# A change to a kernel

A Trainium2 kernel in raw Bass. Each change is traced through the code before it is run; then its result is given, and at the end why.

## The inputs

From the reference program:

~~~python
D_MODEL = 1024
BATCH = 1
SEQ = 256
DEPTH = 2
CHUNK = 64
Q_BLOCK = 128
HEAD_DIM = 64
ROPE_DIM = HEAD_DIM // 4
ROPE_THETA = 500000.0
RMS_EPS = 1e-6
A_HEADS = D_MODEL // (2 * HEAD_DIM)
A_WIDTH = A_HEADS * HEAD_DIM
B_HEADS = D_MODEL // (4 * HEAD_DIM)
B_QK_WIDTH = B_HEADS * 2 * HEAD_DIM
B_VDIM = 2 * HEAD_DIM
B_WIDTH = B_HEADS * B_VDIM
C_WIDTH = D_MODEL // 2
CONV_W = 3
D_HEADS = D_MODEL // (2 * HEAD_DIM)
D_WIDTH = D_HEADS * HEAD_DIM
D_LEFT_CHUNKS = 8
D_BAND = (D_LEFT_CHUNKS + 1) * CHUNK
REL_CLIP = 128
X_HEADS = 4
X_HEAD_DIM = D_MODEL // X_HEADS
N_MEM = 256
D_FF = 2816
N_EVEN = (DEPTH + 1) // 2
N_ODD = DEPTH // 2
EVEN_SIZES = (A_WIDTH, A_WIDTH, A_WIDTH, A_HEADS, B_QK_WIDTH, B_QK_WIDTH, B_WIDTH)
ODD_SIZES = (C_WIDTH, C_WIDTH, C_WIDTH, D_WIDTH, D_WIDTH, D_WIDTH)
EVEN_IN = 3 * A_WIDTH + A_HEADS + 2 * B_QK_WIDTH + B_WIDTH
ODD_IN = 3 * C_WIDTH + 3 * D_WIDTH
EVEN_MIX = A_WIDTH + B_WIDTH
ODD_MIX = C_WIDTH + D_WIDTH
RET_HEADS = 4
def setup_inputs(seed=0):
    out = dict(first_inputs(seed))
    for name, value in second_inputs(seed + 1).items():
        if name != "x":
            out[name + "_2"] = value
    return out
def setup_inputs(seed=0):
    import zlib
    import numpy as np
    out = dict(_drawn_inputs(seed))
    spreads = {}
    factors = {'odd_qk_gains': 8.0,
     'x_qk_gains': 4.244,
     'gla_b_a_2': 17.194,
     'ffn_post_norm_2': 2.785,
     'ffn_pre_norm_2': 3.062,
     'gla_w_a2_2': 2.703,
     'mix_norm_2': 2.764}
    for name, (base, spread) in spreads.items():
        noise = np.random.default_rng([zlib.crc32(name.encode()), seed]).standard_normal(out[name].shape)
        drawn = base * np.exp(spread * noise) if base else spread * noise
        out[name] = jnp.asarray(drawn.astype(out[name].dtype))
    for name, factor in factors.items():
        out[name] = (out[name] * factor).astype(out[name].dtype)
    return out
~~~

## The kernel

This version passes the check below. Parts that the changes do not touch are left out, as marked.

~~~python
from collections import namedtuple
from contextlib import ExitStack
import numpy as np
import concourse.bass as bass
from concourse import mybir
F32 = mybir.dt.float32
F32R = mybir.dt.float32r
I32 = mybir.dt.int32
ALU = mybir.AluOpType
ACT = mybir.ActivationFunctionType
AX = mybir.AxisListType
P = 128
T = 256
D = 1024
KB = D // P
FF = 2816
HB = FF // P
CW = 256
# ... lines 19 to 24 stand in the diff
BANKS = 4
class Stages:
    pass
class Progress:
    def __init__(self):
        self.split = self.evac = self.chain = 0
        self.sums = self.at = None
# ... lines 32 to 42 left out
Unit = namedtuple("Unit", "raw half k0 nk first last out mode src need slot free held")
# ... lines 44 to 47 left out
def gain_columns():
    at, n = {}, 0
    for name, width in ([(f"ln{l}{j}", 8) for l in range(2) for j in range(5)]
# ... lines 51 to 54 left out
        n += width
    return at, n
def plan_stream(io):
    loads, units, outs, lin = [], [], [], {}
    slot, holder = 0, [None] * RING
    def add(name, chunks, rows, mode, src, need, frees=lambda c: OTHER, width=CW, row0=0, turn=0):
        nonlocal slot
        u0, o0, halves = len(units), len(outs), width // P
        for c, (w, col) in enumerate(chunks):
            if mode == "T" and slot % 2:
                slot = (slot + 1) % RING
            for k0 in range(row0, rows, 8):
                nk = min(8, rows - k0)
                top = (k0 + turn) % KB if turn else k0
                loads.append((w[top * P:(top + nk) * P, col:col + width].rearrange("(k p) n -> p k n", p=P), nk, width))
                for half in range(halves):
                    out = o0 + halves * c + half
                    first, last = k0 == row0, k0 + nk == rows
# ... lines 73 to 79 left out
                    slot = (slot + 1) % RING
        lin[name] = Linear(u0, len(units), o0, len(outs))
    def cols(w, c0, n):
# ... lines 83 to 90 left out
        for name, c0, width in parts:
# ... lines 92 to 139 left out
def build(nc, io, out):
    loads, units, outs, lin = plan_stream(io)
    GC, NG = gain_columns()
    freed, count = [], [0, 0, 0]
    for _, kind in outs:
# ... lines 145 to 157 left out
    with ExitStack() as ctx:
        def sb(name, shape, dt=F32):
            return ctx.enter_context(nc.sbuf_tensor(name, shape, dt))
        def sem(name):
            return ctx.enter_context(nc.semaphore(name))
        x = sb("x", [P, KB, T])
        before_normed = sb("before_normed", [P, 16])
        hn_hi = sb("hn_hi", [P, KB, T], F32R)
        hn_lo = sb("hn_lo", [P, KB, T], F32R)
        mn_hi = sb("mn_hi", [P, KB, T], F32R)
        mn_lo = sb("mn_lo", [P, KB, T], F32R)
        raw = sb("raw", [P, RING, 8, CW])
        before_weights = sb("before_weights", [P, 16])
        w_hi = sb("w_hi", [P, RING, 8, P], F32R)
        w_lo = sb("w_lo", [P, RING, 8, P], F32R)
        t1 = sb("t1", [P, KB, T])
        t2 = sb("t2", [P, KB, T])
        keep = sb("keep", [P, 16, T])
        prob = sb("prob", [P, 3, 2, T])
        probT = sb("probT", [P, 2, 2, T])
        gains = sb("gains", [P, NG])
        mats = sb("mats", [P, 7, P])
        colc = sb("colc", [P, 4])
# ... lines 181 to 185 left out
        pos = sb("pos", [P, T], I32)
# ... lines 187 to 189 left out
        ident, ones, ones64, perm_rope, perm_ret = (mats[:, i, :] for i in range(5))
        key_before = mats[:, 5, 0:64]
        eps_col, rope_freq = colc[:, 0:1], colc[:, 1:2]
        acc = ctx.enter_context(nc.psum_tensor("acc", [P, BANKS, 512], F32))
        wide = ctx.enter_context(nc.psum_tensor("wide", [P, 4, 512], F32))
        raw_in = [sem(f"raw_in{i}") for i in range(RING)]
        w_hi_ready, w_lo_ready, unit_done = sem("w_hi_ready"), sem("w_lo_ready"), sem("unit_done")
        gate_evac, out_evac = sem("gate_evac"), sem("out_evac")
        hn_hi_ready, hn_lo_ready = sem("hn_hi_ready"), sem("hn_lo_ready")
        mn_hi_ready, mn_lo_ready = sem("mn_hi_ready"), sem("mn_lo_ready")
# ... lines 200 to 206 stand in the diff
        scores, biased, expd, probs, turned, turned_copied = (
            sem("scores"), sem("biased"), sem("expd"), sem("probs"), sem("turned"), sem("turned_copied"))
        attended, att_out = sem("attended"), sem("att_out")
        masks_in, pos_in, lam_in, wa_in, tables_in = (
            sem("masks_in"), sem("pos_in"), sem("lam_in"), sem("wa_in"), sem("tables_in"))
        gate_step = sem("gate_step")
        gates_spread, gates_masked, gates_plain = sem("gates_spread"), sem("gates_masked"), sem("gates_plain")
        rope_step = sem("rope_step")
        lam_step = sem("lam_step")
        conv_done = sem("conv_done")
        ret_s, ret_p, ret_o, ret_meaned, ret_silu = sem("ret_s"), sem("ret_p"), sem("ret_o"), sem("ret_meaned"), sem("ret_silu")
        ret_squared, ret_gated, ret_sums, ret_std, ret_normed = (
            sem("ret_squared"), sem("ret_gated"), sem("ret_sums"), sem("ret_std"), sem("ret_normed"))
        gla_mm, gla_dve, gla_act = sem("gla_mm"), sem("gla_dve"), sem("gla_act")
        values_meaned, kv_done, states_done, outs_done = (
            sem("values_meaned"), sem("kv_done"), sem("states_done"), sem("outs_done"))
        outs_squared, outs_gated, outs_sums, outs_std, outs_normed = (
            sem("outs_squared"), sem("outs_gated"), sem("outs_sums"), sem("outs_std"), sem("outs_normed"))
        final_out = sem("final_out")
        inverted = sem("inverted")
        keys_sq, keys_added, keys_scaled, keys_sums, keys_std = (
            sem("keys_sq"), sem("keys_added"), sem("keys_scaled"), sem("keys_sums"), sem("keys_std"))
        query_sq, query_sums, query_std = sem("query_sq"), sem("query_sums"), sem("query_std")
        band_in, band_masked = sem("band_in"), sem("band_masked")
        memk_out = work[:, 0:8, :]
        cat = keep[:, 0:8, :]
# ... lines 233 to 395 left out
        def dest_ap(i):
            name, u = name_of[i], units[i]
# ... lines 398 to 401 left out
        def next_of(weave, done, step, steps):
            n = len(weave) * (step + 1) // steps
            return n + 1 if n < len(weave) and units[weave[n]].mode == "T" and units[weave[n]].half else n
        wants_column = [any(u.mode == "T" and u.src == "hn" and u.need == g for u in units) for g in range(14)]
        rcol = small[:, 46:48]
        r_vmean, r_gate, r_squares, r_rstd = small[:, 0:8], work[:, 24:28, :], t1[:, 0:4, :], t2[:, 0:4, :]
        g_q, g_k, g_v = work[:, 16:20, :], work[:, 20:24, :], vals(32, 8)
        g_kdec, g_kdecT = t1[:, 0:4, :], t1[:, 4:8, :]
        g_scores = prob[:, 0:2, :, :].rearrange("p s a t -> p (s a t)").rearrange("p (h n q) -> p h n q", h=4, n=4)
        carry = keep[:, 8:12, :]
        g_state = work[:, 4:16, :].rearrange("p (n h) e -> p n h e", n=3)
        g_decay, g_vmean = small[:, 0:16], small[:, 16:24]
        g_gate, g_squares, g_rstd = work[:, 24:32, :], t1[:, 0:4, :], t2[:, 4:8, :]
# ... lines 415 to 423 left out
        lam_sum, lam_exp, neg_lam = small[:, 40:42], small[:, 42:44], small[:, 44:45]
        fills = {"hn": (hn_hi, hn_lo, hn_hi_ready, hn_lo_ready), "mn": (mn_hi, mn_lo, mn_hi_ready, mn_lo_ready)}
        def forget_z(i):
            return t2[0:8, 2 + i, :]
        block = ctx.enter_context(nc.Block())
# ... lines 429 to 442 stand in the diff
            sp.wait_ge(final_out, 16 * KB // 2)
        @block.tensor
        def _(pe):
            s = Stages()
            state = Progress()
            def lead_pair(i):
                pair = [(n, units[n], w_hi[:, units[n].slot], w_lo[:, units[n].slot], out_ap(units[n].out)) for n in (i, i + 1)]
                for n, u, _, _, _ in pair:
                    wait_free(pe, u.out)
                    pe.wait_ge(w_hi_ready, n + 1)
                    pe.wait_ge(w_lo_ready, n + 1)
                for j in range(KB):
                    pe.wait_ge(hn_hi_ready, 8 * units[i].need + j + 1)
                    pe.wait_ge(hn_lo_ready, 8 * units[i].need + j + 1)
                    for n, u, wh, wl, bank in pair:
                        nc.tensor.matmul(bank, wh[:, j, :], hn_hi[:, j, :], start=j == 0, stop=False)
                        nc.tensor.matmul(bank, wh[:, j, :], hn_lo[:, j, :], start=False, stop=False)
                        mm = nc.tensor.matmul(bank, wl[:, j, :], hn_hi[:, j, :], start=False, stop=j == KB - 1)
                        if j == KB - 1:
                            mm.then_inc(unit_done, 1)
                if state.sums is not None:
                    sum_squares()
            def unit(i):
                u = units[i]
# ... lines 467 to 470 left out
                if u.first:
                    wait_free(pe, u.out)
                pe.wait_ge(w_hi_ready, i + 1)
                if u.src == "hid":
# ... lines 475 to 477 left out
                else:
                    a_hi, a_lo, r_hi, r_lo = fills[u.src]
                fresh = u.src != "hid" and (i == 0 or units[i - 1][8:10] + (units[i - 1].k0,) != u[8:10] + (u.k0,))
                if u.mode == "F":
                    wh, wl = w_hi[:, u.slot], w_lo[:, u.slot]
                    bank = out_ap(u.out)
                    for j in range(u.nk):
# ... lines 485 to 487 left out
                        nc.tensor.matmul(bank, wh[:, j, :], a_hi[:, u.k0 + j, :], start=u.first and j == 0, stop=False)
                        nc.tensor.matmul(bank, wh[:, j, :], a_lo[:, u.k0 + j, :], start=False, stop=False)
                    pe.wait_ge(w_lo_ready, i + 1)
                    for j in range(u.nk):
                        mm = nc.tensor.matmul(bank, wl[:, j, :], a_hi[:, u.k0 + j, :], start=False,
                                              stop=u.last and j == u.nk - 1)
                else:
# ... lines 495 to 497 left out
                    pair, t = u.slot - u.half, u.half
                    pe.wait_ge(w_hi_ready, i - u.half + 2)
                    pe.wait_ge(w_lo_ready, i - u.half + 2)
                    bank = out_ap(u.out).rearrange("p (s n) -> p s n", s=2)
                    for j in range(u.nk):
                        ah, al = a_hi[:, j, P * t:P * t + P], a_lo[:, j, P * t:P * t + P]
                        wh, wl = w_hi[:, pair:pair + 2, j, :], w_lo[:, pair:pair + 2, j, :]
                        nc.tensor.matmul(bank, ah, wh, start=j == 0, stop=False)
# ... lines 506 to 512 stand in the diff
                    if isinstance(i, tuple):
                        continue
                    unit(i)
                    if units[i].last:
                        state.evac = freed[units[i].out][1]
            def sum_squares():
                i, column = state.sums
                state.sums = None
                pe.wait_ge(squares_added, 7 * (i + 1))
                mm = nc.tensor.matmul(wide[:, 0, 0:T], ones, t1[:, 0, :], start=True, stop=True)
                if column:
                    for t in range(2):
                        mm = nc.tensor.matmul(wide[:, 1, 2 * t:2 * t + 2], t1[:, 0, P * t:P * t + P], ones[:, 0:2],
                                              start=True, stop=True)
                mm.then_inc(sums_done, 1)
                if not column:
# ... lines 529 to 535 stand in the diff
                sum_squares()
            def residual(c, name, scale, gain):
                take(range(lin[name].u0, lin[name].u1))
            def ffn_up(f, n, c, gain):
                l = lin[f"up{f}"]
                for j, i in enumerate(range(l.u0, l.u1)):
                    unit(i)
                    if n is not None and j == 11:
                        pe.wait_ge(squares_added, 7 * (c.norm + 1))
# ... lines 545 to 550 stand in the diff
                for b in range(nb // 2):
                    mm = nc.tensor.matmul(wide[:, b, :], m, t1[:, 2 * b:2 * b + 2, :].rearrange("p b t -> p (b t)"),
                                          start=True, stop=True)
                mm.then_inc(head_sums, 1)
                take(after)
            def rotate(c, src, perm, cs, sn, between):
# ... lines 557 to 561 left out
                for n, b in enumerate((0, 2, 1, 3)):
# ... lines 563 to 566 left out
                    mm = nc.tensor.matmul(wide[:, n, :], perm, src[:, 2 * b:2 * b + 2, :].rearrange("p b t -> p (b t)"),
# ... lines 568 to 570 left out
            def attend(c, kind, between, final):
                heads, _, values, _ = attention(kind)
# ... lines 573 to 614 left out
            def cross_attend(c, n, xq, xo):
# ... lines 616 to 621 left out
                def score(h):
                    pe.wait_ge(out_evac, freed[units[xq[2 * h + 1]].out][1])
# ... lines 624 to 691 left out
            def retention(c, half):
# ... lines 693 to 710 left out
                def sums(h):
# ... lines 712 to 714 left out
                    nc.tensor.matmul(wide[:, 3, 0:T], ones, r_squares[:, h, :], start=True, stop=True).then_inc(ret_sums, 1)
# ... lines 716 to 756 left out
            def gla_heads(c, gv, mo):
                def products(h):
                    pe.wait_ge(out_evac, freed[units[gv[2 * h + 1]].out][1])
# ... lines 760 to 784 left out
                def sums(h):
# ... lines 786 to 788 left out
                    for e in range(2):
                        mm = nc.tensor.matmul(wide[:, 3, 0:T], ones, g_squares[:, 2 * (h % 2) + e, :], start=e == 0, stop=e == 1)
                    mm.then_inc(outs_sums, 1)
                for h in range(4):
                    take(gv[2 * h:2 * h + 1])
                    if h >= 2:
                        sums(h - 2)
# ... lines 796 to 801 left out
                sums(2)
# ... lines 803 to 805 left out
                sums(3)
# ... lines 807 to 816 left out
        def _(act):
            s = Stages()
            state = Progress()
            def link(ins):
                state.chain += 1
                ins.then_inc(act_chain, 1)
# ... lines 823 to 835 stand in the diff
                        cat_split(state.at, range(*i))
                        continue
                    if units[i].last:
                        state.evac = freed[units[i].out][1]
                    if name_of[i] == "rv":
                        ret_value_means(i)
                    split_after(i)
            def ret_value_means(i):
                act.wait_ge(unit_done, i + 1)
                for e in range(2):
# ... lines 846 to 848 left out
                    nc.scalar.activation(silu_g[:, 0, 0:P], out_ap(units[i].out)[:, P * e:P * e + P], ACT.Copy, scale=1.0 / P,
                                         accum_out=r_vmean[:, n:n + 1]).then_inc(ret_meaned, 1)
            def logs():
                nc.scalar.preload_act_table_set("natural_log_exp_and_others")
            def rsqrt(out, mean_scale, sums, between):
# ... lines 854 to 884 stand in the diff
                if c.fill:
                    act.wait_ge(mn_lo_ready, 8 * c.fill)
                late = 2 if name in PARTED else 0
                for n in range(l.u0, l.u1):
                    u = units[n]
                    if n < l.u1 - max(late, 1):
                        split_after(n)
                    if u.last:
                        act.wait_ge(out_evac, freed[u.out][1])
                        if gain is not None:
                            high(u.out - l.o0, gain)
                        if n < l.u1 - late:
                            square(u.out - l.o0)
                for k in range(KB - late, KB):
                    square(k)
                split_after(l.u1 - 1)
            def ffn_up(f, n, c, gain):
                l = lin[f"up{f}"]
                if f:
                    act.wait_ge(unit_done, last_hid_reader[f - 1] + 1)
                for ch in range(FF // CW):
                    u0, m0 = l.u0 + 4 * ch, HB * f + 2 * ch
                    for h in range(2):
                        split_after(u0 + h)
                        act.wait_ge(gate_evac, m0 + h + 1)
                        nc.scalar.activation(silu_g[:, h, :], silu_g[:, h, :], ACT.Silu).then_inc(silu_done, 1)
                    for h in range(2):
                        split_after(u0 + 2 + h)
                        act.wait_ge(hid_mul, m0 + h + 1)
                        nc.scalar.activation(hid_hi[:, 2 * ch + h, :], hidf[:, h, :], ACT.Copy).then_inc(hid_hi_ready, 1)
                    if n is not None and ch == 1:
                        act.wait_ge(mem_in, 16 * (n + 1))
                        for k in range(8):
                            nc.scalar.activation(t1[:, k, :], keep[:, k, :], ACT.Square).then_inc(squares, 1)
                    if n is not None and ch == 3:
                        act.wait_ge(sums_done, c.norm + 1)
                        rsqrt(t2[:, 0, :], 1.0 / D, wide[:, 1, 0:T], t2[:, 1, :]).then_inc(std_done, 1)
                        if c.fill:
                            act.wait_ge(unit_done, last_reader["mn", c.fill - 1] + 1)
                        for k in range(8):
                            act.wait_ge(normed, 8 * n + k + 1)
                            nc.scalar.activation(mn_hi[:, k, :], t1[:, k, :], ACT.Copy).then_inc(mn_hi_ready, 1)
            def cat_split(c, blocks):
# ... lines 928 to 932 left out
                act.wait_ge(unit_done, last_reader["mn", c.fill - 1] + 1)
                for k in blocks:
                    cat_split_blocks([k])
            def cat_split_blocks(blocks):
                for k in blocks:
                    nc.scalar.activation(mn_hi[:, k, :], cat[:, k, :], ACT.Copy).then_inc(mn_hi_ready, 1)
            def head_norm(c, src, nb, per, gain, before, after):
                act.wait_ge(out_evac, state.evac)
# ... lines 941 to 947 left out
                nc.scalar.activation(t1[:, 0:nb, :], src, ACT.Square).then_inc(head_sq, 1)
# ... lines 949 to 954 left out
            def attend(c, kind, between, final):
# ... lines 956 to 965 left out
                def copy_turned(n):
# ... lines 967 to 969 left out
                    nc.scalar.activation(slot_turned(n), wide[:, 2, 0:TRI], ACT.Copy).then_inc(turned_copied, 1)
                if final and kind == "E":
                    act.wait_ge(unit_done, last_reader["mn", c.fill - 1] + 1)
# ... lines 973 to 992 left out
            def cross_attend(c, n, xq, xo):
                def square_query(h):
                    act.wait_ge(out_evac, freed[units[xq[2 * h + 1]].out][1])
# ... lines 996 to 1013 left out
                def copy_turned(h):
# ... lines 1015 to 1017 left out
                    nc.scalar.activation(probT[:, h % 2, :, :], wide[:, 2, :].rearrange("p (k q) -> p k q", k=2),
                                         ACT.Copy).then_inc(turned_copied, 1)
# ... lines 1020 to 1022 left out
                act.wait_ge(unit_done, last_reader["mn", c.fill - 1] + 1)
# ... lines 1024 to 1060 left out
            def forget_gates(c):
                act.wait_ge(gate_step, 1)
                nc.scalar.activation(forget_z(2), forget_z(1), ACT.Exp, scale=-1.0).then_inc(gate_step, 1)
                act.wait_ge(gate_step, 2)
                nc.scalar.activation(forget_z(2), forget_z(2), ACT.Ln, bias=1.0).then_inc(gate_step, 1)
            def ret_gate(c):
                act.wait_ge(out_evac, state.evac)
# ... lines 1068 to 1099 left out
            def gla_gates(between):
# ... lines 1101 to 1104 left out
                nc.scalar.activation(e, z, ACT.Exp, scale=-1.0).then_inc(gla_act, 1)
# ... lines 1106 to 1109 left out
                nc.scalar.activation(t1[:, 4:8, :], b, ACT.Exp, scale=1.0 / 16.0).then_inc(gla_act, 1)
                nc.scalar.activation(work[:, 4:8, :], b, ACT.Exp, scale=-1.0 / 16.0).then_inc(gla_act, 1)
                take(between[2:4])
                act.wait_ge(gla_dve, 3)
                nc.scalar.activation(work[:, 0:4, :], work[:, 0:4, :], ACT.Exp, scale=1.0 / 16.0).then_inc(gla_act, 1)
                last = b.rearrange("p h t -> p (h t)").rearrange("p (c j) -> p c j", j=64)[:, :, 63]
                nc.scalar.activation(g_decay, last, ACT.Exp, scale=1.0 / 16.0).then_inc(gla_act, 1)
                take(between[4:6])
            def gla_scores(between):
# ... lines 1119 to 1124 left out
                act.wait_ge(out_evac, state.evac)
                nc.scalar.activation(g_gate, g_gate, ACT.Silu).then_inc(gla_act, 1)
                logs()
            def gla_heads(c, gv, mo):
                def value_mean(i):
                    act.wait_ge(unit_done, i + 1)
# ... lines 1131 to 1144 left out
                act.wait_ge(unit_done, last_reader["mn", c.fill - 1] + 1)
# ... lines 1146 to 1174 left out
        def _(dve):
            s = Stages()
            state = Progress()
            def link(ins):
                state.chain += 1
                ins.then_inc(dve_chain, 1)
# ... lines 1181 to 1193 stand in the diff
                        cat_split(state.at, range(*i))
                        continue
                    u, name = units[i], name_of[i]
                    dve.wait_ge(unit_done, i + 1)
                    ps = out_ap(u.out)
                    if name == "af":
                        ins = nc.vector.tensor_tensor(forget_z(0), ps[0:8], rstd[0:8, 0, :], ALU.mult)
                    elif name == "ga":
                        ins = nc.vector.tensor_tensor(t2[96:128, 6, :], ps[96:128], rstd[96:128, 0, :], ALU.mult)
                    elif name in PARTIAL:
                        k = u.out - lin[name].o0
                        ins = nc.vector.tensor_tensor(x[:, k, :], x[:, k, :], ps, ALU.add)
                    elif u.src == "mn":
                        ins = nc.vector.tensor_copy(dest_ap(i), ps)
                    elif u.mode == "F":
                        ins = nc.vector.tensor_tensor(dest_ap(i), ps, rstd[:, 0, :], ALU.mult)
                    elif name == "rv":
                        n = 2 * (i - lin[name].u0)
                        dve.wait_ge(ret_meaned, n + 2)
                        for e in range(2):
                            ins = nc.vector.tensor_scalar(dest_ap(i)[:, P * e:P * e + P], ps[:, P * e:P * e + P],
                                                          r_vmean[:, n + e:n + e + 1], rcol[:, u.half:u.half + 1],
                                                          ALU.subtract, ALU.mult)
                    elif name == "gv":
                        n = i - lin[name].u0
                        dve.wait_ge(values_meaned, n + 1)
                        ins = nc.vector.tensor_scalar(dest_ap(i), ps, g_vmean[:, n:n + 1], rcol[:, u.half:u.half + 1],
                                                      ALU.subtract, ALU.mult)
                    else:
                        ins = nc.vector.tensor_scalar(dest_ap(i), ps, rcol[:, u.half:u.half + 1], None, ALU.mult)
                    ins.then_inc(out_evac, 1)
                    state.evac = freed[u.out][1]
# ... lines 1226 to 1232 stand in the diff
                    link(nc.vector.scalar_tensor_tensor(x_gain[:, 2 * n:2 * n + 2], gains[:, g:g + 2], CW ** -0.5,
                                                        gains[:, g + 2:g + 4], ALU.mult, ALU.mult))
            def low(k, gen, gain):
                dve.wait_ge(hn_hi_ready, 8 * gen + k + 1)
# ... lines 1237 to 1251 stand in the diff
                link(nc.vector.tensor_scalar(a, n, rope_freq, None, ALU.mult))
                link(nc.vector.tensor_scalar(n, a, 1.0 / TWO_PI, None, ALU.mult))
                link(nc.vector.tensor_scalar(n, n, ROUND, None, ALU.add))
                link(nc.vector.tensor_scalar(n, n, -ROUND, None, ALU.add))
                for part in TWO_PI_PARTS:
                    link(nc.vector.scalar_tensor_tensor(a, n, -part, a, ALU.mult, ALU.add))
                link(nc.vector.tensor_scalar(m, a, PI, -TWO_PI, ALU.is_gt, ALU.mult))
                link(nc.vector.tensor_tensor(a, a, m, ALU.add))
# ... lines 1260 to 1271 stand in the diff
                for k in range(8):
                    nc.vector.scalar_tensor_tensor(t1[:, k, :], x[:, k, :], gains[:, gain + k:gain + k + 1], rstd[:, 0, :],
                                                   ALU.mult, ALU.mult).then_inc(normed, 1)
            def cat_split(c, blocks):
                for k in blocks:
                    dve.wait_ge(mn_hi_ready, 8 * c.fill + k + 1)
                    nc.vector.tensor_tensor(mn_lo[:, k, :], cat[:, k, :], mn_hi[:, k, :].bitcast(F32), ALU.subtract)\
                        .then_inc(mn_lo_ready, 1)
            def residual(c, name, scale, gain):
# ... lines 1281 to 1283 left out
                for n in range(l.u0, l.u1):
                    u = units[n]
                    if u.last:
                        k = u.out - l.o0
                        dve.wait_ge(unit_done, n + 1)
                        if u.src == "hid":
                            link(nc.vector.scalar_tensor_tensor(hidf[:, k % 2, :], out_ap(u.out), scale, rstd[:, 0, :],
# ... lines 1291 to 1294 left out
                        if gain is not None:
                            later.append(k)
                    if n < l.u1 - (2 if name in PARTED else 1):
                        split_after(n)
                    for k in later:
                        low(k, c.gen, gain)
                    later = []
                split_after(l.u1 - 1)
                dve.wait_ge(out_evac, freed[l.o1 - 1][1])
            def ffn_up(f, n, c, gain):
                l = lin[f"up{f}"]
                def scaled(h):
                    dve.wait_ge(unit_done, u0 + h + 1)
                    nc.vector.tensor_tensor(silu_g[:, h, :], out_ap(units[u0 + h].out), rstd[:, 0, :], ALU.mult)\
                        .then_inc(gate_evac, 1)
                def mul(h):
                    dve.wait_ge(unit_done, u0 + 2 + h + 1)
# ... lines 1312 to 1317 left out
                def low_hid(h):
                    dve.wait_ge(hid_hi_ready, m0 + h + 1)
                    dve.wait_ge(hid_mul, m0 + h + 1)
                    nc.vector.tensor_tensor(hid_lo[:, 2 * ch + h, :], hidf[:, h, :], hid_hi[:, 2 * ch + h, :].bitcast(F32),
                                            ALU.subtract).then_inc(hid_lo_ready, 1)
# ... lines 1323 to 1343 left out
            def head_norm(c, src, nb, per, gain, before, after):
# ... lines 1345 to 1348 left out
                for b in range(nb):
                    ins = nc.vector.scalar_tensor_tensor(src[:, b, :], src[:, b, :], gain_col(gain[b]), t2[:, b, :],
# ... lines 1351 to 1353 left out
            def rotate(c, src, perm, cs, sn, between):
                if c.rot == 0:
                    dve.wait_ge(head_normed, c.head)
                else:
                    dve.wait_ge(tables_in, 16 * 3)
                    dve.wait_ge(out_evac, state.evac)
# ... lines 1360 to 1367 left out
            def attend(c, kind, between, final):
                _, bias_of, _, out0 = attention(kind)
                per = 1 if kind == "B" else 2
                state.at = c
                def bias(m):
# ... lines 1373 to 1377 left out
                    nc.vector.tensor_reduce(pair_nmax[:, m % 2, :, 0], p[:, :, 0:P], AX.X, ALU.max, negate=True).then_inc(biased, 1)
                    nc.vector.tensor_reduce(pair_nmax[:, m % 2, :, 1], p[:, :, P:TRI], AX.X, ALU.max, negate=True).then_inc(biased, 1)
# ... lines 1380 to 1400 left out
                dve.wait_ge(masks_in, 32)
# ... lines 1402 to 1428 left out
            def cross_attend(c, n, xq, xo):
                def bias(h):
# ... lines 1431 to 1439 left out
                    for qt in range(2):
                        ins = nc.vector.scalar_tensor_tensor(prob[:, g % 3, qt, :], wide[:, h % 2, T * qt:T * qt + T],
                                                             query_rstd[:, h, qt:qt + 1], key_rstd[:, h, :], ALU.mult, ALU.mult)
                    link(ins)
                    nc.vector.tensor_reduce(nmax[:, g % 3, :], prob[:, g % 3, :, :], AX.X, ALU.max, negate=True)\
                        .then_inc(biased, 1)
                def normalise(h):
                    g = c.att + h
                    dve.wait_ge(expd, g + 1)
                    link(nc.vector.reciprocal(rinv[:, g % 3, :], rsum[:, g % 3, :]))
                    p = prob[:, g % 3, :, :]
# ... lines 1451 to 1471 left out
                bias(3)
                take(xo[0:1])
                normalise(3)
                copy_out(2)
                take(xo[1:4])
# ... lines 1477 to 1482 stand in the diff
                link(nc.vector.tensor_scalar(a, z, -1.0, None, ALU.mult))
                nc.vector.tensor_tensor(a, a, z, ALU.max).then_inc(gate_step, 1)
            def forget_sums(c):
                z, a, e, f = (forget_z(i) for i in range(4))
                dve.wait_ge(gate_step, 3)
                link(nc.vector.scalar_tensor_tensor(f, z, 0.0, e, ALU.min, ALU.subtract))
                link(nc.vector.memset(a, 1.0))
                link(nc.vector.tensor_tensor_scan(z, a, f, 0.0, ALU.mult, ALU.add))
                nc.vector.tensor_scalar(ncum, z, -1.0, None, ALU.mult).then_inc(gate_step, 1)
            def gate_biases(c):
                dve.wait_ge(masks_in, 32)
# ... lines 1494 to 1503 left out
            def conv(ids):
                cb, cc, ch, y = work[:, 24:28, :], work[:, 28:32, :], work[:, 32:36, :], t1[:, 0:4, :]
                w = gains[:, GC["conv"]:GC["conv"] + 12]
                dve.wait_ge(out_evac, state.evac)
                for b in range(4):
                    link(nc.vector.tensor_tensor(ch[:, b, :], cc[:, b, :], ch[:, b, :], ALU.mult))
                    link(nc.vector.tensor_scalar(y[:, b, :], ch[:, b, :], w[:, 8 + b:9 + b], None, ALU.mult))
                    for back in (1, 2):
                        j = 4 * (2 - back) + b
                        link(nc.vector.scalar_tensor_tensor(y[:, b, back:T], ch[:, b, 0:T - back], w[:, j:j + 1],
# ... lines 1514 to 1549 left out
            def gla_gates(between):
                dve.wait_ge(gla_mm, 1)
                z, a, l, b = work[:, 0:4, :], t1[:, 0:4, :], t1[:, 4:8, :], t2[:, 0:4, :]
# ... lines 1553 to 1555 left out
                link(ins)
# ... lines 1557 to 1559 left out
                link(nc.vector.scalar_tensor_tensor(flat(z), flat(z), 0.0, flat(l), ALU.min, ALU.subtract))
# ... lines 1561 to 1565 left out
                nc.vector.tensor_tensor(flat(z).rearrange("p (c j) -> p c j", j=64), chunks[:, :, 63:64].to_broadcast([P, 16, 64]),
                                        chunks, ALU.subtract).then_inc(gla_dve, 1)
                take(between[3:6])
            def gla_scores(between):
                dve.wait_ge(out_evac, state.evac)
                dve.wait_ge(gla_act, 6)
                flat = lambda v: v.rearrange("p h t -> p (h t)")
                nc.vector.tensor_tensor(g_kdec, g_k, work[:, 0:4, :], ALU.mult).then_inc(gla_dve, 1)
                take(between[0:1])
                dve.wait_ge(gla_dve, 4)
                nc.vector.tensor_tensor(g_k, g_k, work[:, 4:8, :], ALU.mult)
                nc.vector.scalar_tensor_tensor(flat(g_q), flat(g_q), float(P) ** -0.5, flat(t1[:, 4:8, :]), ALU.mult, ALU.mult)\
# ... lines 1578 to 1583 stand in the diff
                    ins = nc.vector.tensor_tensor(g_scores[rows, :, r::2, :].rearrange("p h c q -> p (h c) q"),
                                                  wide[rows, 2, :].rearrange("p (a q) -> p a q", q=64),
                                                  key_before[rows].unsqueeze(1).to_broadcast([64, 8, 64]), ALU.mult)
                ins.then_inc(gla_dve, 1)
                take(between[3:6])
            def gla_heads(c, gv, mo):
                def states(h):
                    dve.wait_ge(kv_done, h + 1)
                    link(nc.vector.tensor_copy(g_state[:, 0, h, :], wide[:, 0, 0:T]))
                    link(nc.vector.scalar_tensor_tensor(g_state[:, 1, h, :], g_state[:, 0, h, :], g_decay[:, 4 * h + 1:4 * h + 2],
# ... lines 1594 to 1634 left out
        def _(pool):
            s = Stages()
            def add_squares(i):
                for k in range(1, 8):
                    pool.wait_ge(squares, 8 * i + k + 1)
                    if 7 * i + k > 1:
                        pool.wait_ge(squares_added, 7 * i + k - 1)
# ... lines 1642 to 1656 stand in the diff
                    pool.dma_start(keep[:, 0:8, :], io["mem"].rearrange("(k p) t -> p k t", p=P)).then_inc(mem_in, 16)
                if n is not None:
                    add_squares(c.norm)
            def residual(c, name, scale, gain):
                add_squares(c.norm)
                if name == "down2":
                    pool.wait_ge(unit_done, lin[name].u1)
                    pool.dma_start(work[:, 40:42, :], io["masks"][:, 2:4, :]).then_inc(band_in, 16)
                    pool.dma_start(work[:, 8:14, :], io["band"][:, 0:6, :]).then_inc(band_in, 16)
                    pool.dma_start(keep[:, 8:14, :], io["band"][:, 6:12, :]).then_inc(band_in, 16)
                if name == "down4":
                    pool.wait_ge(unit_done, lin[name].u1)
                    pool.dma_start(work[:, 0:4, :], io["rotations"]).then_inc(tables_in, 16)
                    pool.dma_start(work[:, 4:6, :], io["masks"][:, 4:6, :]).then_inc(tables_in, 16)
                    pool.dma_start(keep[:, 8:16, :], io["decay"]).then_inc(tables_in, 16)
# ... lines 1672 to 1686 left out
def constants():
    f32 = np.float32
    p = np.arange(P)
    mats = np.zeros((P, 7, P), f32)
    mats[:, 0] = np.eye(P)
# ... lines 1692 to 1701 left out
    cols = np.zeros((P, 4), f32)
# ... lines 1703 to 1712 left out
    masks = np.zeros((P, 6, T), f32)
# ... lines 1714 to 1759 left out
def kernel(**inputs):
# ... lines 1761 to 1766 left out
    io = {k[3:]: nc.dram_tensor(k, a.shape, mybir.dt.from_np(a.dtype), kind="ExternalInput").ap() for k, a in arrays.items()}
# ... lines 1768 to 1771 left out
~~~

## The check

Each version is built for the chip and then run in the instruction-level simulator with its race detector on. The run must end, and the outputs must be finite and agree with the reference within bounds. A version can fail by a data race, a semaphore race, a deadlock, NaN or inf, wrong values, a read of memory that it has not written, or a refusal by the build. The simulator fills memory that was never written with NaN and refuses most reads of bytes that still belong to an earlier tile.

## Change 1, to the kernel above

~~~diff
--- before.py
+++ after.py
@@ -19,6 +19,7 @@
 TRI = 3 * P
 EPS = 1e-6
 MEM_NORMS = 2
+WARM = 9
 LAMBDA_INIT = 0.8 - 0.6 * float(np.exp(-0.0))
 GATE, UP, OTHER = range(3)
 RING = 4
@@ -200,7 +201,8 @@
         silu_done, hid_mul, hid_hi_ready, hid_lo_ready = sem("silu_done"), sem("hid_mul"), sem("hid_hi_ready"), sem("hid_lo_ready")
         squares_added = sem("squares_added")
         squares, sums_done, std_done, normed = sem("squares"), sem("sums_done"), sem("std_done"), sem("normed")
-        const_in, mats_in, mem_in, x_in = sem("const_in"), sem("mats_in"), sem("mem_in"), sem("x_in")
+        const_in, mats_in, mem_in, x_in = sem("const_in"), sem("mats_in"), sem("mem_in"), [sem(f"x_in{i}") for i in range(2)]
+        cols_in, more_mats_in, first_half_in = sem("cols_in"), sem("more_mats_in"), sem("first_half_in")
         dve_chain, act_chain, pool_chain = sem("dve_chain"), sem("act_chain"), sem("pool_chain")
         head_sq, head_sums, head_std, head_normed = sem("head_sq"), sem("head_sums"), sem("head_std"), sem("head_normed")
         rot_done, rot_added = sem("rot_done"), sem("rot_added")
@@ -429,14 +431,17 @@
         @block.sync
         def _(sp):
             sp.dma_start(gains[:, :], io["gains"]).then_inc(const_in, 16)
-            sp.dma_start(x[:, :, :], io["x"].rearrange("(k p) t -> p k t", p=P)).then_inc(x_in, 16)
+            for k in range(0, KB, 4):
+                sp.dma_start(x[:, k:k + 4, :], io["x"].rearrange("(k p) t -> p k t", p=P)[:, k:k + 4, :])\
+                    .then_inc(x_in[k // 4], 16)
             for r, (src, nk, width) in enumerate(loads):
-                if r == 1:
-                    sp.dma_start(mats[:, :, :], io["mats"]).then_inc(mats_in, 16)
-                    sp.dma_start(colc[:, :], io["cols"]).then_inc(mats_in, 16)
+                first = 0
+                if r == 0:
+                    first = P
+                    sp.dma_start(raw[:, 0, 0:nk, 0:P], src[:, :, 0:P]).then_inc(first_half_in, 16)
                 if r >= RING:
                     sp.wait_ge(w_lo_ready, last_of_load[r - RING] + 1)
-                sp.dma_start(raw[:, r % RING, 0:nk, 0:width], src).then_inc(raw_in[r % RING], 16)
+                sp.dma_start(raw[:, r % RING, 0:nk, first:width], src[:, :, first:width]).then_inc(raw_in[r % RING], 16)
             for k in range(0, KB, 2):
                 sp.wait_ge(normed, KB * MEM_NORMS + k + 2)
                 sp.dma_start(out.rearrange("(k p) t -> p k t", p=P)[:, k:k + 2, :], t1[:, k:k + 2, :]).then_inc(final_out, 16)
@@ -506,7 +511,7 @@
                         nc.tensor.matmul(bank, ah, wl, start=False, stop=False)
                         mm = nc.tensor.matmul(bank, al, wh, start=False, stop=j == u.nk - 1)
                 mm.then_inc(unit_done, 1)
-                if state.sums is not None and u.src == "hn" and i >= BANKS - 1:
+                if state.sums is not None and u.src == "hn" and i >= BANKS - 2:
                     sum_squares()
             def take(ids):
                 for i in ids:
@@ -529,7 +534,9 @@
                     for b in range(3):
                         nc.tensor.transpose(wide[:, 1, P * b:P * b + P], x[:, b, 0:P], ident)
             def setup():
-                pe.wait_ge(mats_in, 32)
+                pe.wait_ge(mats_in, 16)
+                for _ in range(WARM):
+                    nc.tensor.matmul(wide[:, 3, 0:T], ones, mats[:, 0:2, :].rearrange("p a n -> p (a n)"), start=True, stop=True)
             def rms(i, column):
                 state.sums = (i, column)
             def write_out(gain):
@@ -545,6 +552,7 @@
                         nc.tensor.matmul(wide[:, 1, 0:T], ones, t1[:, 0, :], start=True, stop=True).then_inc(sums_done, 1)
             def head_norm(c, src, nb, per, gain, before, after):
                 take(before)
+                pe.wait_ge(more_mats_in, 16)
                 pe.wait_ge(gates_masked, 8)
                 pe.wait_ge(head_sq, c.head + 1)
                 m = ones64 if per == 64 else ones
@@ -823,13 +831,18 @@
                 act.wait_ge(act_chain, state.chain)
             def split_after(i):
                 while state.split < len(units) and (units[state.split].free or 0) <= i + 1:
-                    n, u = state.split, units[state.split]
+                    split_next()
+            def split_next():
+                n, u = state.split, units[state.split]
+                if n == 0:
+                    act.wait_ge(first_half_in, 16)
+                else:
                     act.wait_ge(raw_in[u.raw % RING], 16 * (u.raw // RING + 1))
-                    if u.free is not None:
-                        act.wait_ge(unit_done, u.free)
-                    nc.scalar.activation(w_hi[:, u.slot, 0:u.nk, :], raw[:, u.raw % RING, 0:u.nk, P * u.half:P * u.half + P],
-                                         ACT.Copy).then_inc(w_hi_ready, 1)
-                    state.split = n + 1
+                if u.free is not None:
+                    act.wait_ge(unit_done, u.free)
+                nc.scalar.activation(w_hi[:, u.slot, 0:u.nk, :], raw[:, u.raw % RING, 0:u.nk, P * u.half:P * u.half + P],
+                                     ACT.Copy).then_inc(w_hi_ready, 1)
+                state.split = n + 1
             def take(ids):
                 for i in ids:
                     if isinstance(i, tuple):
@@ -854,31 +867,39 @@
                 link(nc.scalar.activation(between, sums, ACT.Ln, scale=mean_scale, bias=eps_col))
                 return nc.scalar.activation(out, between, ACT.Exp, scale=-0.5)
             def setup():
+                act.dma_start(pos[:, :], io["positions"].partition_broadcast(P)).then_inc(pos_in, 16)
+                act.dma_start(colc[:, :], io["cols"]).then_inc(cols_in, 16)
+                act.dma_start(mats[:, 0:2, :], io["mats"][:, 0:2, :]).then_inc(mats_in, 16)
+                nc.scalar.preload_act_table_set("trig_and_small")
+                act.wait_ge(cols_in, 16)
                 act.wait_ge(const_in, 16)
-                act.wait_ge(x_in, 16)
             def high(k, gain):
                 nc.scalar.activation(hn_hi[:, k, :], x[:, k, :], ACT.Copy, scale=gains[:, gain + k:gain + k + 1])\
                     .then_inc(hn_hi_ready, 1)
             def square(k):
                 nc.scalar.activation(t1[:, k, :], x[:, k, :], ACT.Square).then_inc(squares, 1)
             def first_fill(gain):
-                for k in range(8):
-                    high(k, gain)
-                split_after(-1)
-                for k in range(8):
-                    square(k)
-                act.wait_ge(mats_in, 32)
-                act.wait_ge(lam_step, 1)
-                nc.scalar.activation(lam_exp, lam_sum, ACT.Exp).then_inc(lam_step, 1)
+                for part in range(2):
+                    act.wait_ge(x_in[part], 16)
+                    for k in range(4 * part, 4 * part + 4):
+                        high(k, gain)
+                for part in range(2):
+                    split_next()
+                    for k in range(4 * part, 4 * part + 4):
+                        square(k)
                 act.wait_ge(rope_step, 1)
                 nc.scalar.activation(rope_s, hidf[:, 0:1, :], ACT.Sin).then_inc(rope_step, 1)
                 nc.scalar.activation(hidf[:, 1:2, :], hidf[:, 0:1, :], ACT.Sin, scale=0.5).then_inc(rope_step, 1)
+                split_after(-1)
             def rms(i, column):
                 logs()
                 act.wait_ge(sums_done, i + 1)
                 if column:
                     rsqrt(rcol, 1.0 / D, wide[:, 1, 0:4:2], small[:, 48:50])
                 rsqrt(rstd[:, 0, :], 1.0 / D, wide[:, 0, 0:T], rstd[:, 1, :]).then_inc(std_done, 1)
+                if i == 0:
+                    act.wait_ge(lam_step, 1)
+                    nc.scalar.activation(lam_exp, lam_sum, ACT.Exp).then_inc(lam_step, 1)
             def residual(c, name, scale, gain):
                 l = lin[name]
                 act.wait_ge(unit_done, last_reader["hn", c.gen - 1] + 1)
@@ -1181,13 +1202,15 @@
                 dve.wait_ge(dve_chain, state.chain)
             def split_after(i):
                 while state.split < len(units) and (units[state.split].free or 0) <= i + 1:
-                    n, u = state.split, units[state.split]
-                    dve.wait_ge(w_hi_ready, n + 1)
-                    if u.free is not None:
-                        dve.wait_ge(unit_done, u.free)
-                    nc.vector.tensor_tensor(w_lo[:, u.slot, 0:u.nk, :], raw[:, u.raw % RING, 0:u.nk, P * u.half:P * u.half + P],
-                                            w_hi[:, u.slot, 0:u.nk, :].bitcast(F32), ALU.subtract).then_inc(w_lo_ready, 1)
-                    state.split = n + 1
+                    split_next()
+            def split_next():
+                n, u = state.split, units[state.split]
+                dve.wait_ge(w_hi_ready, n + 1)
+                if u.free is not None:
+                    dve.wait_ge(unit_done, u.free)
+                nc.vector.tensor_tensor(w_lo[:, u.slot, 0:u.nk, :], raw[:, u.raw % RING, 0:u.nk, P * u.half:P * u.half + P],
+                                        w_hi[:, u.slot, 0:u.nk, :].bitcast(F32), ALU.subtract).then_inc(w_lo_ready, 1)
+                state.split = n + 1
             def take(ids):
                 for i in ids:
                     if isinstance(i, tuple):
@@ -1226,7 +1249,6 @@
                     split_after(i)
             def setup():
                 dve.wait_ge(const_in, 16)
-                dve.wait_ge(x_in, 16)
                 link(nc.vector.tensor_scalar(gain_col("subln"), gain_col("subln"), 1.0 - LAMBDA_INIT, None, ALU.mult))
                 for n in range(2):
                     g = GC[f"x{n}"]
@@ -1237,15 +1259,7 @@
                 nc.vector.scalar_tensor_tensor(hn_lo[:, k, :], x[:, k, :], gains[:, gain + k:gain + k + 1],
                                                hn_hi[:, k, :].bitcast(F32), ALU.mult, ALU.subtract).then_inc(hn_lo_ready, 1)
             def first_fill(gain):
-                for k in range(8):
-                    low(k, 0, gain)
-                split_after(-1)
-                dve.wait_ge(mats_in, 32)
-                dve.wait_ge(lam_in, 16)
-                lp = prob[:, 0, 0, :].rearrange("p (a b d) -> p a b d", a=2, b=2)
-                pr = prob[:, 1, 0, 0:128].rearrange("p (a d) -> p a d", a=2)
-                link(nc.vector.tensor_tensor(pr, lp[:, :, 0, :], lp[:, :, 1, :], ALU.mult))
-                nc.vector.tensor_reduce(lam_sum, pr, AX.X, ALU.add).then_inc(lam_step, 1)
+                dve.wait_ge(cols_in, 16)
                 dve.wait_ge(pos_in, 16)
                 a, n, m = hidf[:, 0, :], hidf[:, 1, :], silu_g[:, 0, :]
                 link(nc.vector.tensor_copy(n, pos[:, :]))
@@ -1260,12 +1274,23 @@
                 link(nc.vector.tensor_scalar(m, a, -PI, TWO_PI, ALU.is_lt, ALU.mult))
                 link(nc.vector.tensor_tensor(a, a, m, ALU.add))
                 nc.vector.tensor_scalar(a, a, PI, -PI, ALU.min, ALU.max).then_inc(rope_step, 1)
-                dve.wait_ge(lam_step, 2)
-                link(nc.vector.tensor_tensor(neg_lam, lam_exp[:, 1:2], lam_exp[:, 0:1], ALU.subtract))
-                link(nc.vector.tensor_scalar(neg_lam, neg_lam, -LAMBDA_INIT, None, ALU.add))
+                for k in range(8):
+                    low(k, 0, gain)
+                split_next()
+                split_next()
+                dve.wait_ge(squares, 8)
+                link(nc.vector.tensor_tensor(t1[:, 0:4, :], t1[:, 0:4, :], t1[:, 4:8, :], ALU.add))
+                link(nc.vector.tensor_tensor(t1[:, 0:2, :], t1[:, 0:2, :], t1[:, 2:4, :], ALU.add))
+                nc.vector.tensor_tensor(t1[:, 0, :], t1[:, 0, :], t1[:, 1, :], ALU.add).then_inc(squares_added, 7)
+                split_after(-1)
                 dve.wait_ge(rope_step, 3)
                 link(nc.vector.tensor_tensor(n, n, n, ALU.mult))
                 link(nc.vector.tensor_scalar(rope_c, hidf[:, 1:2, :], -2.0, 1.0, ALU.mult, ALU.add))
+                dve.wait_ge(lam_in, 16)
+                lp = prob[:, 0, 0, :].rearrange("p (a b d) -> p a b d", a=2, b=2)
+                pr = prob[:, 1, 0, 0:128].rearrange("p (a d) -> p a d", a=2)
+                link(nc.vector.tensor_tensor(pr, lp[:, :, 0, :], lp[:, :, 1, :], ALU.mult))
+                nc.vector.tensor_reduce(lam_sum, pr, AX.X, ALU.add).then_inc(lam_step, 1)
             def rms(i, column):
                 dve.wait_ge(std_done, i + 1)
             def write_out(gain):
@@ -1477,6 +1502,9 @@
                 copy_out(3)
                 take(xo[4:8])
             def forget_gates(c):
+                dve.wait_ge(lam_step, 2)
+                link(nc.vector.tensor_tensor(neg_lam, lam_exp[:, 1:2], lam_exp[:, 0:1], ALU.subtract))
+                link(nc.vector.tensor_scalar(neg_lam, neg_lam, -LAMBDA_INIT, None, ALU.add))
                 dve.wait_ge(out_evac, state.evac)
                 z, a, e, f = (forget_z(i) for i in range(4))
                 link(nc.vector.tensor_scalar(z, z, gain_col("fb")[0:8], None, ALU.add))
@@ -1578,6 +1606,7 @@
                     .then_inc(gla_dve, 1)
                 take(between[1:3])
                 dve.wait_ge(pool_chain, 4)
+                dve.wait_ge(more_mats_in, 16)
                 dve.wait_ge(gla_mm, 3)
                 for r in range(2):
                     rows = slice(64 * r, 64 * r + 64)
@@ -1642,15 +1671,15 @@
                     nc.gpsimd.tensor_tensor(t1[:, 0, :], t1[:, 0, :], t1[:, k, :], ALU.add).then_inc(squares_added, 1)
             def setup():
                 pool.dma_start(prob[:, 0, 0, :], io["lam"].partition_broadcast(P)).then_inc(lam_in, 16)
-                pool.dma_start(pos[:, :], io["positions"].partition_broadcast(P)).then_inc(pos_in, 16)
-                pool.dma_start(keep[:, 0:8, :], io["mem"].rearrange("(k p) t -> p k t", p=P)).then_inc(mem_in, 16)
-                pool.dma_start(keep[:, 8:10, :], io["masks"][:, 0:2, :]).then_inc(masks_in, 16)
-                pool.dma_start(keep[:, 10:12, :], io["masks"][:, 2:4, :]).then_inc(masks_in, 16)
                 nc.gpsimd.memset(wa2[96:128, :], 0.0).then_inc(pool_chain, 1)
                 pool.wait_ge(pool_chain, 1)
                 pool.dma_start(wa2[112:128, :], io["wa2"]).then_inc(wa_in, 16)
             def first_fill(gain):
-                add_squares(0)
+                pool.wait_ge(raw_in[1], 16)
+                pool.dma_start(keep[:, 0:8, :], io["mem"].rearrange("(k p) t -> p k t", p=P)).then_inc(mem_in, 16)
+                pool.dma_start(mats[:, 2:7, :], io["mats"][:, 2:7, :]).then_inc(more_mats_in, 16)
+                pool.dma_start(keep[:, 8:10, :], io["masks"][:, 0:2, :]).then_inc(masks_in, 16)
+                pool.dma_start(keep[:, 10:12, :], io["masks"][:, 2:4, :]).then_inc(masks_in, 16)
             def ffn_up(f, n, c, gain):
                 if f == 1:
                     pool.wait_ge(mn_lo_ready, 8 * c.fill)
~~~

### Trace

1. The hunks in the diff's order.
 - A constant `WARM = 9`.
 - `x_in` becomes two semaphores; `cols_in`, `more_mats_in` and `first_half_in` are new.
 - SP loads `x` in two halves, no longer loads `mats` and `colc`, and splits load 0 into columns 0:128 and 128:256 of `raw[:, 0]`.
 - PE runs `sum_squares` from unit 2 on rather than unit 3.
 - PE setup waits `mats_in` 16 and issues nine matmuls into `wide[:, 3, 0:T]`.
 - PE `head_norm` waits `more_mats_in`.
 - ACT gains `split_next`, with unit 0 waiting `first_half_in`.
 - ACT setup issues three DMAs and a table preload; `first_fill` is reordered; the lambda Exp moves to `rms`.
 - DVE gains `split_next`, loses its `x_in` wait, does the rotary chain first, adds the first squares itself, and moves lambda; `neg_lam` moves to `forget_gates`.
 - DVE `gla_scores` waits `more_mats_in`.
 - Pool setup loses four DMAs; `first_fill` waits `raw_in[1]`, then loads `mem`, `mats[:, 2:7]` and masks.

2. Load 0. SP issues `raw[:, 0, 0:nk, 0:P]` with `first_half_in` += 16, then `raw[:, 0, 0:nk, 128:width]` with `raw_in[0]` += 16. For r = 1, 2, 3, `first` is 0, so whole loads follow. On ACT, n = 0 waits `first_half_in` 16 and reads columns 0:128. For n = 1, `u.raw` 0 gives `raw_in[0]` >= 16 and columns 128:256.
 Can n = 1 read half 0's bytes without a wait? Its slice is `P * u.half:P * u.half + P`, which is the second half. DVE reads raw after `w_hi_ready` n+1, which follows ACT's wait. Reload r = 4 waits `w_lo_ready` for `last_of_load[0] + 1`, so both halves have been consumed. `raw_in[0]` still gains 16 per ring turn, so `16 * (u.raw // RING + 1)` stays right. This needs load 0 to be 256 wide; `width=CW` is the default, and the first `add` call is in left-out lines.

3. x. ACT `first_fill` waits `x_in[0]` before `high` 0..3 and `x_in[1]` before `high` 4..7; the squares come after both. Does DVE now read `x` unguarded? `low(k)` waits `hn_hi_ready` 8*0+k+1, posted by ACT after its `x_in` wait, so the DMA is ordered before it. Each half has its own semaphore, so an early completion of one cannot fill the other's count.

4. gains and colc. ACT setup waits `cols_in` and `const_in` 16 before any use. DVE keeps `const_in` in setup, and `first_fill` waits `cols_in` before `rope_freq`. `eps_col` is used by ACT in `rsqrt`, after its own wait. `pos` is loaded by ACT's DMA; DVE waits `pos_in` 16 before `tensor_copy(n, pos)`. ACT may issue DMAs, and these are plain copies without a cast.

5. Do ACT and DVE block each other in `first_fill`? ACT: high 0..7, split unit 0, squares 0..3, split unit 1, squares 4..7, then `rope_step` 1. DVE: the rotary chain down to `.then_inc(rope_step, 1)`, needing only `cols_in` and `pos_in`. Then low 0..7 (ACT posts all eight first), two splits (`w_hi_ready` 1, 2), `squares` 8, three additions, then `split_after(-1)`.
 ACT goes on with both Sins (`rope_step` 3) and its own `split_after(-1)`, giving `w_hi_ready` 3, 4 for DVE. DVE then waits `rope_step` 3, already posted. No cycle. Both engines resume `split_after` from `state.split` = 2, so no unit is split twice.

6. First squares on DVE. The adds are 0:4 += 4:8, 0:2 += 2:4, then 0 += 1, in place with equal ranges and with `link` waits between the first two and their successors. The sum over eight blocks is complete in `t1[:, 0]`. `squares_added` += 7 gives the 7 that PE waits for (`7 * (0 + 1)`). The overview in the Trainium skill says compute semaphores step by 1; is 7 refused? The skill states no refusal of another amount by the build, so a small doubt stays.
 Pool's next `add_squares(1)`: k = 1 waits `squares` 10 and, since 8 > 1, `squares_added` 7; its first increment makes 8. The numbers line up with the old count, and DVE's increment precedes Pool's.
 WAR on `t1`: ACT writes new squares after `sums_done` 1, hence after PE's read and DVE's adds.

7. PE order. `i >= BANKS - 2` makes unit 2 the first trigger. Unit 2 needs `w_lo_ready` 3, which DVE posts after `squares_added`; then `sum_squares` finds 7 already met. If `lead_pair(0)` runs instead, it waits for 7 after units 0 and 1, whose lows precede the additions. Neither order blocks. ACT's `rms` then sees `sums_done` and posts `std_done`. The `not column` transposes read `x`, ordered through `squares` and `squares_added`.

8. Warm matmuls. They wait `mats_in` 16, now a single DMA of `mats[:, 0:2]`; `ones` is index 1 and the moving operand is `[128, 256]` over both. The output is 256 fp32, half of bank 3, `start=True` each time, nothing accumulates. Does another engine touch `wide[:, 3]` then? Every printed later use begins with a PE write that its reader waits for, and PE matmuls complete in order. Remaining waits of `mats_in` 32 were those in ACT and DVE, and both are removed.

9. `mats[:, 2:7]`. Readers are `ones64`, the two permutations and `key_before`. PE `head_norm` waits `more_mats_in` 16 after `take(before)` and before `m`; `rotate`'s permutation and retention come later on the same engine in the network's natural order. DVE waits before `key_before` in `gla_scores`.
 Is there an earlier PE reader, such as the gate spreading behind `gates_spread`? Its lines are left out; `ident` would be covered by `mats_in`. Index 6's reader is also unseen. This is the residual risk.

10. Lambda. `lam_in` comes from Pool's DMA; DVE multiplies and reduces, `lam_step` 1, at the end of its `first_fill`. ACT in `rms` with i = 0 posts `std_done` first, then waits `lam_step` 1, then Exp makes 2. DVE `rms` waits `std_done`, so no cycle is possible. `neg_lam` is computed in `forget_gates` after `lam_step` 2. Could attention read `neg_lam` earlier? `head_norm` on PE waits `gates_masked` 8, so the gates precede the normalised heads and attention. `logs()` precedes the Exp, and the set holds exp.
 The scratch `prob[:, 0:2, 0]` and `hidf` are finished by DVE and ACT before later users start.

11. Pool. `raw_in[1]` >= 16 can be met only by load 1, because load 5 waits for load 1's units. `mem`, masks and the rest have waits of 16 and 32 unchanged. `pool_chain` counts do not change, as the memsets that raise it stay where they were. `mem_in` is issued before `ffn_up` reaches its square of `keep`.

12. Weighing. No printed line yields a certain fault. Left over are an unseen early reader of `mats[:, 2:7]` (a race) and the increment of 7. The riskiest new access is DVE's in-place sum over `t1`, closed by `dve.wait_ge(squares, 8)` before it and `squares_added` 7 after it. The forecast is a pass.

Verdict before the run: it passes the check (chance of passing: 77 in 100).

### Result

The version passed the check.

## Why change 1 passed

A near version failed with a semaphore race:

~~~text
SemaphoreRace: Activation (I-22164) waits for semaphore $125 x_in >= 16, which can be met by SP (I-53) (incremented it to 16) and also by SP (I-54) (incremented it to 32): on hardware the wait may pass after either.
~~~

From that version to this one:

~~~diff
--- before.py
+++ after.py
@@ -202,5 +202,5 @@
         squares_added = sem("squares_added")
         squares, sums_done, std_done, normed = sem("squares"), sem("sums_done"), sem("std_done"), sem("normed")
-        const_in, mats_in, mem_in, x_in = sem("const_in"), sem("mats_in"), sem("mem_in"), sem("x_in")
+        const_in, mats_in, mem_in, x_in = sem("const_in"), sem("mats_in"), sem("mem_in"), [sem(f"x_in{i}") for i in range(2)]
         cols_in, more_mats_in, first_half_in = sem("cols_in"), sem("more_mats_in"), sem("first_half_in")
         dve_chain, act_chain, pool_chain = sem("dve_chain"), sem("act_chain"), sem("pool_chain")
@@ -433,5 +433,6 @@
             sp.dma_start(gains[:, :], io["gains"]).then_inc(const_in, 16)
             for k in range(0, KB, 4):
-                sp.dma_start(x[:, k:k + 4, :], io["x"].rearrange("(k p) t -> p k t", p=P)[:, k:k + 4, :]).then_inc(x_in, 16)
+                sp.dma_start(x[:, k:k + 4, :], io["x"].rearrange("(k p) t -> p k t", p=P)[:, k:k + 4, :])\
+                    .then_inc(x_in[k // 4], 16)
             for r, (src, nk, width) in enumerate(loads):
                 first = 0
@@ -880,5 +881,5 @@
             def first_fill(gain):
                 for part in range(2):
-                    act.wait_ge(x_in, 16 * (part + 1))
+                    act.wait_ge(x_in[part], 16)
                     for k in range(4 * part, 4 * part + 4):
                         high(k, gain)
~~~

The easiest place to break was the split load of `x`. SP issues two DMAs back to back with no wait between them. The near version let both add 16 to one `x_in`, and ACT waited `16 * (part + 1)`. Its message says the wait for `x_in >= 16` "can be met by SP (I-53)" and "also by SP (I-54)". So after the first wait ACT could not know that blocks 0 to 3 had landed before `high(0, gain)` read them.

Here `.then_inc(x_in[k // 4], 16)` sends k = 0 to `x_in[0]` and k = 4 to `x_in[1]`, and ACT waits `act.wait_ge(x_in[part], 16)`. Each semaphore has one increment, so 16 has one meaning. The message states the checker's rule. The Trainium skill's DMA page gives the chip's reason: DMAs in flight complete in no fixed order, and two sharing a semaphore can fill each other's count.

DVE lost its own `x_in` wait, but `low` waits `dve.wait_ge(hn_hi_ready, 8 * gen + k + 1)`, which ACT posts after its wait. The split of load 0 follows the same pattern: `first_half_in` for one half, `raw_in[0]` for the other.

The trace in hindsight. The forecast was right. Step 3 decided it: "Each half has its own semaphore". Step 2 closed the same question for load 0.

Step 4's "ACT setup waits `cols_in` and `const_in` 16 before any use" speaks of ACT and holds, and DVE has its own waits.

Step 6's doubt about `.then_inc(squares_added, 7)` is settled for build and simulator. Step 9's doubt about an earlier reader of `mats[:, 2:7]` is settled for the race detector; it rested on left-out lines, as did step 2's width of load 0, step 8's later uses of `wide[:, 3]` and step 10's order of attention after the gates.

To carry over. When one DMA is split into several issued without a wait between them, check that no wait for some of them, but not all, can be met with the increment of a DMA that the wait does not count.
